# A change to a kernel

A Trainium2 kernel in raw Bass. Each change is traced through the code before it is run; then its result is given, and at the end why.

## The inputs

From the reference program:

~~~python
D_MODEL = 1024
BATCH = 1
SEQ = 1024
DEPTH = 2
QBLOCK = 128
WINDOW = 128
EPS = 1e-6
ROPE_THETA = 10000.0
MLA_HEADS = D_MODEL // 128
MLA_Q_RANK = D_MODEL // 4
MLA_KV_RANK = D_MODEL // 8
MLA_NOPE = 64
MLA_ROPE = 32
MLA_V = 64
SWA_HEADS = D_MODEL // 128
SWA_KV_HEADS = SWA_HEADS // 4
SWA_HEAD_DIM = 64
FOX_HEADS = D_MODEL // 64
FOX_HEAD_DIM = 64
FOX_WIDTH = FOX_HEADS * FOX_HEAD_DIM
FORGET_BIAS_INIT = 2.0
EVEN_WIDTH = MLA_HEADS * MLA_V + SWA_HEADS * SWA_HEAD_DIM
EVEN_SPLITS = (MLA_Q_RANK, MLA_KV_RANK, MLA_ROPE, SWA_HEADS * SWA_HEAD_DIM,
               SWA_KV_HEADS * SWA_HEAD_DIM, SWA_KV_HEADS * SWA_HEAD_DIM, EVEN_WIDTH)
ODD_SPLITS = (FOX_WIDTH, FOX_WIDTH, FOX_WIDTH, FOX_HEADS, FOX_WIDTH)
N_EVEN = (DEPTH + 1) // 2
N_ODD = DEPTH // 2
DEPTH_2 = 1
MIX_WIDTH = D_MODEL
MLSTM_WIDTH = D_MODEL // 2
MLSTM_HEADS = 4
MLSTM_HEAD_DIM = MLSTM_WIDTH // MLSTM_HEADS
CHUNK = 64
CONV_WIDTH = 4
POOL_WIDTH = MIX_WIDTH - MLSTM_WIDTH
MEM_LEN = 256
def setup_inputs(seed=0):
    out = dict(first_inputs(seed))
    for name, value in second_inputs(seed + 1).items():
        if name != "x":
            out[name + "_2"] = value
    return out
def setup_inputs(seed=0):
    import zlib
    import numpy as np
    out = dict(_drawn_inputs(seed))
    spreads = {}
    factors = {'e_g_in': 3.056,
     'e_g_q_a': 8.0,
     'e_g_kv_a': 8.0,
     'e_sinks': 36.514,
     'b_i_2': 64.0,
     'head_norm_g_2': 4.912,
     'router_bias_2': 2.912,
     'ln_moe_b_2': 2.853,
     'o_g_in': 8.0,
     'o_b_f': 5.364,
     'pool_scale_2': 3.677}
    for name, (base, spread) in spreads.items():
        noise = np.random.default_rng([zlib.crc32(name.encode()), seed]).standard_normal(out[name].shape)
        drawn = base * np.exp(spread * noise) if base else spread * noise
        out[name] = __import__('jax').numpy.asarray(drawn.astype(out[name].dtype))
    for name, factor in factors.items():
        out[name] = (out[name] * factor).astype(out[name].dtype)
    return out
~~~

## The kernel

This version passes the check below. Parts that the changes do not touch are left out, as marked.

~~~python
from contextlib import ExitStack
import concourse.bass as bass
from concourse import mybir
F32 = mybir.dt.float32
BF16 = mybir.dt.bfloat16
I32 = mybir.dt.int32
U32 = mybir.dt.uint32
ALU = mybir.AluOpType
ACT = mybir.ActivationFunctionType
AXX = mybir.AxisListType.X
MUL, ADD, SUB, MAX, MIN = ALU.mult, ALU.add, ALU.subtract, ALU.max, ALU.min
S = 1024
D = 1024
NT = 8
NK = 8
# ... lines 16 to 42 left out
KW = 256
class Event:
    def __init__(self, sem, base=0):
        self.sem, self.base, self.n = sem, base, 0
    def block(self, n):
        at = self.n
        self.n += n
        return at
    def again(self, n=0):
        at = self.block(n)
        return Event(self.sem, self.base + at)
class Waits:
    def __init__(self, eng):
        self.eng, self.seen, self.kept = eng, {}, {}
# ... lines 57 to 60 left out
    def wait_ge(self, event, value):
        if value > self.seen.get(id(event), 0):
            self.eng.wait_ge(event.sem, event.base + value)
            self.seen[id(event)] = value
class Chain:
    def __init__(self, eng, sem):
        self.eng, self.sem, self.n = eng, sem, 0
# ... lines 68 to 70 left out
    def done(self):
        self.eng.wait_ge(self.sem, self.n)
def program(nc, x, positions, e_g_in, e_w_in, e_g_q_a, e_w_q_up, e_g_kv_a, e_w_kv_up, e_sinks, e_w_out,
# ... lines 74 to 78 left out
    with ctx:
        def event(name):
            return Event(ctx.enter_context(nc.semaphore(name)))
        vec, act, pe, pool, sync = nc.vector, nc.scalar, nc.tensor, nc.gpsimd, nc.sync
        A = ctx.enter_context(nc.sbuf_tensor("arena", [128, 52920], F32))
        PS = ctx.enter_context(nc.psum_tensor("banks", [128, 4096], F32))
        identb = ctx.enter_context(nc.sbuf_tensor("identb", [128, 128], BF16))
        maskq = ctx.enter_context(nc.sbuf_tensor("maskq", [128, 128], BF16))
# ... lines 87 to 103 left out
        HT = area(32 * KW).rearrange("p (k s) -> p k s", k=8)
        OT = area(32 * KW).rearrange("p (k s) -> p k s", k=8)
        WR = [area(16 * KW) for _ in range(4)]
        X0 = top[0]
        XB = [area(4 * KW) for _ in range(3)]
# ... lines 109 to 113 left out
        def scr(kb, words):
            return SCR[:, int(kb * KW):int(kb * KW) + words]
        def bank(b, n=1):
            return PS[:, 512 * b:512 * (b + n)]
        def cols(buf, t):
            return buf[:, :, 128 * t:128 * t + 128]
        def tiled(buf, k):
            return buf.rearrange("p (k c) -> p k c", k=k)
        st_at = [0]
        def stats(n):
            a = st_at[0]
            st_at[0] += n
            assert st_at[0] <= 528
            return ST[:, a:a + n]
        def mm(o, a, b, start, stop):
            return pe.matmul(o, a, b, start=start, stop=stop)
        def tr(o, a):
            return pe.transpose(o, a, ident)
        d_w = [event(f"weights_{i}_landed") for i in range(4)]
        w_at = {}
        def weights(name, slot, parts):
            d_w[slot].n += 16 * parts
            w_at[name] = (d_w[slot], d_w[slot].n)
            return WR[slot]
# ... lines 138 to 140 left out
        w1 = weights("up", 1, 3)
        wqk, wkv = tiled(w1[:, 0:1536], 2), w1[:, 1536:2560]
        w_g1 = tiled(weights("gates of mla", 2, 1), 8)
        VM = tiled(WR[3], 8)
# ... lines 145 to 166 left out
        V = Waits(vec)
        C = Waits(act)
        P = Waits(pe)
        G = Waits(pool)
        Y = Waits(sync)
        vs = Chain(vec, c_v.sem)
        cs = Chain(act, c_a.sem)
        gs = Chain(pool, event("pool_step").sem)
# ... lines 175 to 185 left out
        def over(*events):
            return [(e, e.n) for e in events]
        def meet(eng, stage):
            for e, n in stage:
                eng.wait_ge(e, n)
# ... lines 191 to 202 left out
        CN = [SCR[:, 2432:2880], SCR[:, 2880:3328]]
        XN = [scr(52, 1024), scr(56, 1024)]
        cosT = tiled(w1[:, 2560:2816], 8)
        sinT = tiled(w1[:, 2816:3072], 8)
        CQT, CKVT, KPT = OT[:, 6:8, :], w1[:, 3072:4096], OT[0:32, 4, :]
# ... lines 208 to 211 left out
        lat_proj, lat_sq, lat_eps, lat_root = event("latents_projected"), event("latents_squared"), event("latents_variance"), event("latents_root")
        lat_normed, lat_turned, lat_out = event("latents_normed"), event("latents_turned"), event("latents_out")
# ... lines 214 to 292 left out
        def turn_tile(src, n, b4=4, b5=5):
# ... lines 294 to 308 left out
        def pe_entry():
            P.wait_ge(d_c, 16)
            for i in range(NT + 2):
# ... lines 312 to 328 left out
                if i >= 2:
# ... lines 330 to 332 left out
                    tb, cn = bank(t % 2), CN[t % 2]
# ... lines 334 to 336 left out
        def act_entry_squares(t):
            C.wait_ge(d_x[t % 3], 16 * (t // 3 + 1))
            C.wait_ge(x_turned, 2 * t - 2)
            act.activation(XN[t % 2], XB[t % 3], ACT.Square, scale=1.0 / 32.0,
                           accum_out=ent[t % 3][:, 0:1]).then_inc(sq_done.sem, 1)
        def act_entry():
            act_entry_squares(0)
            act_entry_squares(1)
            for i in range(NT + 2):
                if i >= 2:
# ... lines 347 to 351 left out
                    act.activation(cn[:, 256:384], lb[:, 256:384], ACT.Square, scale=128.0 ** -0.5,
                                   accum_out=s[:, 1:2]).then_inc(lat_sq.sem, 1)
# ... lines 354 to 363 left out
        def dve_entry_norm(t):
            V.wait_ge(pow_done, t + 1)
            vec.scalar_tensor_tensor(XN[t % 2], XB[t % 3], ent[t % 3][:, 2:3], GN, MUL, MUL).then_inc(xn_done.sem, 1)
        def dve_entry():
# ... lines 368 to 372 left out
            for i in range(NT + 3):
# ... lines 374 to 383 left out
                if i < NT:
                    V.wait_ge(x_turned, 2 * i + 2)
                    vec.tensor_copy(HT[:, 4:8, 128 * i:128 * i + 128], tiled(bank(5), 4)).then_inc(ht_v.sem, 1)
                if i >= 3:
                    t = i - 3
                    tb = bank(t % 2)
                    V.wait_ge(lat_turned, t + 1)
                    vec.tensor_copy(OT[:, 6:8, 128 * t:128 * t + 128], tiled(tb[:, 0:256], 2))
                    vec.tensor_copy(CKVT[:, 128 * t:128 * t + 128], tb[:, 256:384])
                    vec.tensor_copy(KPT[:, 128 * t:128 * t + 128], tb[0:32, 384:512]).then_inc(lat_out.sem, 1)
# ... lines 394 to 397 left out
                if 2 <= i <= NT + 1:
                    t = i - 2
                    lb, cn, s = bank(6 + t % 2), CN[t % 2], an2[t % 3]
                    V.wait_ge(lat_root, t + 1)
# ... lines 402 to 407 left out
        def pool_entry():
# ... lines 409 to 411 left out
            for i in range(NT + 2):
# ... lines 413 to 416 left out
                if i >= 2:
                    s = an2[(i - 2) % 3]
                    G.wait_ge(lat_eps, i - 1)
                    root(s[:, 4:6], s[:, 2:4]).then_inc(lat_root.sem, 1)
        QT8 = tiled(scr(0, 8192), 8)
        KA = [scr(32 + 4 * i, 1024) for i in range(4)]
        QTOK = [scr(48, 1024), scr(52, 1024)]
# ... lines 424 to 430 left out
        queries_over = over(v_out, qt_a, qt_v, kpe_done, q_turned)
        def pe_queries():
            meet(P, entry_over)
            landed(P, "up")
            for i in range(NT + 1):
                if i < NT:
                    P.wait_ge(v_out, i - 1)
                    sb, gb = bank(2 * (i % 2), 2), bank(6 + i % 2)
                    for n in range(2):
                        for k in range(2):
                            mm(sb[:, 512 * n:512 * n + 384], CQT[:, k, 128 * i:128 * i + 128],
                               wqk[:, k, 384 * n:384 * n + 384], k == 0, k == 1)
# ... lines 443 to 450 stand in the diff
                    P.wait_ge(qt_a, t)
                    P.wait_ge(qt_v, t)
                    for half in range(2):
                        tb = bank(4 + half)
                        for j in range(4):
                            h = 4 * half + j
                            m = tr(tb[0:96, 128 * j:128 * j + 128], QTOK[t % 2][:, 96 * h:96 * h + 96])
                        m.then_inc(q_turned.sem, 1)
        def act_queries():
            meet(C, entry_over)
            for i in range(NT + 1):
                if i < NT:
                    C.wait_ge(q_proj, i + 1)
                    C.wait_ge(q_turned, 2 * i - 2)
                    sb, gb, qt = bank(2 * (i % 2), 2), bank(6 + i % 2), QTOK[i % 2]
                    for n in range(2):
                        act.activation(qt[:, 384 * n:384 * n + 384], sb[:, 512 * n:512 * n + 384], ACT.Copy, scale=MSC)
                    act.activation(VM[:, i, :], gb, ACT.Copy, scale=0.5).then_inc(v_out.sem, 1)
                if i >= 1:
                    t = i - 1
                    C.wait_ge(q_turned, 2 * t + 1)
                    act.activation(QT8[0:96, 0:4, 128 * t:128 * t + 128], tiled(bank(4)[0:96, :], 4),
                                   ACT.Copy).then_inc(qt_a.sem, 1)
        def dve_queries():
            meet(V, entry_over)
            for i in range(NT + 1):
                if i < NT:
# ... lines 478 to 480 left out
                    co = cosT[:, i:i + 1, :].to_broadcast([128, 8, 32])
                    s0 = sinT[:, i:i + 1, 0:16].to_broadcast([128, 8, 16])
                    s1 = sinT[:, i:i + 1, 16:32].to_broadcast([128, 8, 16])
# ... lines 484 to 489 left out
                if 1 <= i <= 4:
                    vec.tensor_copy(KA[i - 1][64:96, :], KPT).then_inc(kpe_done.sem, 1)
                if i >= 1:
                    t = i - 1
                    V.wait_ge(q_turned, 2 * t + 2)
                    vec.tensor_copy(QT8[0:96, 4:8, 128 * t:128 * t + 128],
                                    tiled(bank(5)[0:96, :], 4)).then_inc(qt_v.sem, 1)
        at8 = [stats(8) for _ in range(6)]
        s_done, mx_done, ex_done = event("scores"), event("row_max"), event("exponentials")
# ... lines 499 to 633 stand in the diff
            act.activation(GE[u % 2][:, 0:128], src, ACT.Tanh, scale=0.5).then_inc(f_a.sem, 1)
        def dve_gate(dst, src, u, f):
# ... lines 636 to 746 stand in the diff
        SW = [scr(20 + 2 * i, 512) for i in range(4)]
        PW = [scr(28 + 2 * i, 512) for i in range(8)]
        GRS = [tiled(scr(44, 512), 4), tiled(XB[2][:, 512:1024], 4)]
        GRTS = scr(46, 512)
        DM = CST[:, C_DM:C_DM + 256]
# ... lines 752 to 760 left out
        swa_f, swa_fa, swa_g = f_pe.block(50), f_a.block(50), gate_done.block(32)
        swa_over = over(sw_gated, sw_out, f_a, gate_done, sw_turned, sw_pv)
# ... lines 763 to 771 left out
        def pe_swa_unit(unit, b, free):
            P.wait_ge(f_a, swa_fa + free)
            P.wait_ge(gate_done, swa_g + swa_gates(free))
            kind, q, j = unit
# ... lines 776 to 789 left out
            m.then_inc(f_pe.sem, 1)
        def act_swa_unit(unit, b):
            kind, q, j = unit
            C.wait_ge(f_pe, swa_f + SWA_UNITS.index(unit) + 1)
            if kind == "k":
# ... lines 795 to 798 left out
                m.then_inc(f_a.sem, 1)
            elif kind == "v":
                act.activation(VS[:, j, :], bank(b)[:, 0:128], ACT.Copy, scale=0.5).then_inc(f_a.sem, 1)
            elif kind == "q":
                C.wait_ge(ws_done, 8 * (q - 1))
                act.activation(QS[q % 2][:, 512 * j:512 * j + 512], bank(b), ACT.Copy, scale=0.125).then_inc(f_a.sem, 1)
            else:
                act_gate(bank(b)[:, 0:128], 8 * q + j, swa_g + 8 * q + j - 1)
        def dve_swa_unit(unit, b):
            kind, q, j = unit
# ... lines 809 to 819 left out
        def pe_swa():
# ... lines 821 to 824 left out
            for s in range(32 + 3):
                if s < 32:
                    p, t = s // 8, s % 8
                    lo = 128 if t == 0 else 0
                    k0 = 128 * t - 128 + lo
                    sc = bank(0, 2)
                    P.wait_ge(sw_added, s)
                    P.wait_ge(f_a, swa_fa + swa_queries(p))
# ... lines 833 to 852 left out
                if 1 <= s <= 32:
                    i = s - 1
                    k = swa_turn["p", i]
                    tb, sw3 = bank(4 + k % 2), tiled(SW[i % 4], 2)
# ... lines 857 to 872 left out
        def act_swa():
# ... lines 874 to 876 left out
            for s in range(32 + 3):
                if s < 32:
                    lo = 128 if s % 8 == 0 else 0
                    sw3, a8 = tiled(SW[s % 4], 2), at8[s % 6]
                    C.wait_ge(sw_max, s + 1)
                    for h in range(2):
                        act.activation(sw3[:, h, lo:256], sw3[:, h, lo:256], ACT.Exp, bias=a8[:, h:h + 1],
                                       accum_out=a8[:, 4 + h:5 + h])
                    act.activation(a8[:, 2:4], a8[:, 2:4], ACT.Exp).then_inc(sw_exp.sem, 1)
                for unit in swa_steps(s)[:1]:
                    act_swa_unit(unit, swa_bank(unit))
                if 1 <= s <= 32:
                    i = s - 1
                    lo = 128 if i % 8 == 0 else 0
# ... lines 891 to 893 left out
                    act.activation(tiled(PW[i % 8], 2)[:, :, lo:256], tiled(bank(4 + k % 2), 2)[:, :, lo:256],
                                   ACT.Copy).then_inc(sw_out.sem, 1)
                for unit in swa_steps(s)[1:]:
                    act_swa_unit(unit, swa_bank(unit))
                if s >= 6 and s % 4 == 2:
# ... lines 899 to 902 left out
                    act.activation(GRTS, bank(4 + k % 2), ACT.Copy).then_inc(sw_out.sem, 1)
        def dve_swa():
            meet(V, mla_over)
            for s in range(32 + 4):
                if s < 32:
                    p, t = s // 8, s % 8
                    lo = 128 if t == 0 else 0
                    sc, sw3, a8 = bank(0, 2), tiled(SW[s % 4], 2), at8[s % 6]
# ... lines 911 to 922 left out
                    vs(vec.tensor_tensor(a8[:, 2:4], snk[:, 2 * p:2 * p + 2], a8[:, 0:2], SUB))
                    vec.tensor_scalar(a8[:, 0:2], a8[:, 0:2], -1.0, None, MUL).then_inc(sw_max.sem, 1)
                if 1 <= s <= 32:
                    a8 = at8[(s - 1) % 6]
                    V.wait_ge(sw_exp, s)
                    vs(vec.tensor_tensor(a8[:, 4:6], a8[:, 4:6], a8[:, 2:4], ADD))
                    vs.done()
                    vs(vec.reciprocal(a8[:, 6:8], a8[:, 4:6]))
                if 2 <= s <= 33:
                    i = s - 2
                    p, t, a8 = i // 8, i % 8, at8[i % 6]
                    V.wait_ge(gate_done, swa_g + i + 1)
# ... lines 935 to 937 left out
                    vec.tensor_tensor(tiled(GRS[i // 4 % 2][:, i % 4, :], 2), tiled(GT[p % 2][:, t, :], 2),
                                      a8[:, 6:8].rearrange("p (h c) -> p h c", c=1).to_broadcast([128, 2, 64]),
                                      MUL).then_inc(sw_gr.sem, 1)
                if s >= 7 and s % 4 == 3:
                    g = s // 4 - 1
                    V.wait_ge(sw_pv, g + 1)
                    V.wait_ge(sw_out, swa_turn["o", g] + 1)
                    vec.tensor_tensor(OT[:, 4 + g // 2, 512 * (g % 2):512 * (g % 2) + 512], bank(6), GRTS,
                                      MUL).then_inc(sw_gated.sem, 1)
                for unit in swa_steps(s):
                    dve_swa_unit(unit, swa_bank(unit))
# ... lines 949 to 957 stand in the diff
            load_k(w_o1[1], e_w_out[0][:, 512:1024], d_w[0])
        class Step:
            def __init__(self, sq):
                self.eps, self.pow, self.xn = eps_done.block(NT), pow_done.block(NT), xn_done.block(NT)
                self.sq = sq_done.block(NT) if sq else None
                self.turn, self.a, self.v = x_turned.block(2 * NT), ht_a.block(NT), ht_v.block(NT)
                self.proj, self.res = proj_done.block(NT), res_done.block(NT)
        def load_tile(src, t, st):
            d = d_x[t % 3]
            load(XB[t % 3], src[128 * t:128 * t + 128, :], d)
# ... lines 968 to 972 left out
        def act_turned(st, t):
            C.wait_ge(x_turned, st.turn + 2 * t + 1)
            act.activation(HT[:, 0:4, 128 * t:128 * t + 128], tiled(bank(4), 4), ACT.Copy).then_inc(ht_a.sem, 1)
        def dve_turned(st, t):
            V.wait_ge(x_turned, st.turn + 2 * t + 2)
            vec.tensor_copy(HT[:, 4:8, 128 * t:128 * t + 128], tiled(bank(5), 4)).then_inc(ht_v.sem, 1)
        def act_out_squares(st, i, stored):
            C.wait_ge(res_done, st.res + i + 1)
            C.wait_ge(x_turned, st.turn + 2 * i - 2)
            if stored is not None and i >= 2:
                C.wait_ge(d_sn[i % 2], stored[i % 2] + 16 * (i // 2))
            act.activation(XN[i % 2], XB[i % 3], ACT.Square, scale=1.0 / 32.0,
                           accum_out=ent[i % 3][:, 0:1]).then_inc(sq_done.sem, 1)
        def dve_out_sum(st, i, xb):
            buf = XB[i % 3]
            V.wait_ge(proj_done, st.proj + i + 1)
            x_landed(V, xb, i)
            vec.tensor_tensor(buf, buf, bank(2 * (i % 2), 2), ADD).then_inc(res_done.sem, 1)
        def dve_out_norm(st, i, gains):
            s, buf = ent[i % 3], XB[i % 3]
# ... lines 993 to 996 left out
            vec.scalar_tensor_tensor(XN[i % 2], buf, s[:, 2:3], GN_O, MUL, MUL).then_inc(xn_done.sem, 1)
        left_by_pool, right_by_pool, right_by_dve = lat_root, lat_normed, lat_out
        class PairStep:
            def __init__(self, sq, w, right, left, temps, made=0):
                self.eps, self.pow, self.xn = eps_done.block(NT), pow_done.block(NT), xn_done.block(NT)
                self.sq = sq_done.block(NT) if sq else None
                self.scaled = None if sq else sq_done.again(NT)
                self.turn, self.a, self.v = x_turned.block(2 * NT), ht_a.block(NT), ht_v.block(NT)
                self.proj, self.res = proj_done.block(made), res_done.block(NT)
                self.first, n = made // 2, 4 - made // 2
                self.w, self.right, self.lefts = w, [tiled(r, 4) for r in right], [[tiled(e, 4) for e in s3] for s3 in left]
                self.p1, self.u2, self.u4 = temps
                self.made, self.p1_done = lat_proj.again(7 * n), lat_sq.again(n)
                self.passed, self.added = lat_eps.again(5 * n), lat_turned.again(4 * n)
                self.left, self.right_p, self.right_v = left_by_pool.again(n), right_by_pool.again(2), right_by_dve.again(2)
                self.over = [(self.made, 7 * n), (self.p1_done, n), (self.passed, 5 * n), (self.added, 4 * n)]
# ... lines 1013 to 1016 left out
            def bank(self, p, i):
                return bank((7 * (p - self.first) + i) % 4)
# ... lines 1019 to 1047 left out
        def pe_out_pairs(st, names, before, more=None, ahead=None):
# ... lines 1049 to 1079 left out
        def act_pairs_rms(st, before, stored, made=0, ahead=None):
# ... lines 1081 to 1097 left out
        def act_pairs_ln(st, before, xb, ahead=None, between=None):
# ... lines 1099 to 1141 left out
        def dve_pairs_rms(st, names, before, xb, gains, made=0):
# ... lines 1143 to 1263 left out
        MR = [scr(40 + 2 * h, 512) for h in range(2)]
        SU = [scr(44 + 2 * h, 512) for h in range(2)]
# ... lines 1266 to 1268 left out
        NLK = tiled(XB[2][:, 0:128], 8)
# ... lines 1270 to 1281 left out
        kmax_done, kmax_turned, m_known, m_spread = (e.again() for e in (sw_max, sw_turned, sw_added, ws_done))
# ... lines 1283 to 1297 left out
        def sx(g, h, b, lo, n=1):
# ... lines 1299 to 1409 left out
        def pe_quad(n, j, part=0, parts=1):
# ... lines 1411 to 1665 left out
            def largest(b):
                lo = 128 * max(0, b - 4 * g)
                for h in range(2):
                    fox_emptied(V, ("s", u, b, h))
                    s, mr = sx(g, h, b, lo)[:, 0, :], MR[h][:, lo:512]
                    if b == 0:
                        if g == 0:
                            vs(vec.tensor_copy(mr, s))
                            at[h] = vs.n
                        continue
                    if at[h]:
                        vec.wait_ge(vs.sem, at[h])
                    m = vec.tensor_tensor(mr, sx(g, h, 0, 0)[:, 0, :] if g and b == 1 else mr, s, MAX)
                    if b < 4 * g + 3:
                        vs(m)
                        at[h] = vs.n
                    else:
                        m.then_inc(kmax_done.sem, 1)
# ... lines 1684 to 1822 left out
            def __init__(self, order):
                self.order = order
                self.of = {}
                n = {"a": 0, "v": 0}
                for i, (key, eng) in enumerate(order):
                    self.of[key] = (i, eng, n[eng])
                    n[eng] += 1
                self.p, self.a, self.v = f_pe.block(len(order)), f_a.block(n["a"]), f_v.block(n["v"])
            def bank(self, key):
                return bank(6 + self.of[key][0] % 2)
# ... lines 1833 to 1837 left out
            def emptied(self, eng, key):
                _, by, n = self.of[key]
                if by == "a":
                    eng.wait_ge(f_a, self.a + n + 1)
                else:
                    eng.wait_ge(f_v, self.v + n + 1)
# ... lines 1844 to 1852 left out
        GR = scr(29, 1024)
# ... lines 1854 to 1864 left out
        PSC = stats(4)
# ... lines 1866 to 2353 left out
        def dve_layer_stats(s, buf, eps=LN_EPS):
# ... lines 2355 to 2381 left out
        def dve_pairs_ln(st, names, before, gains, stored, per=16):
# ... lines 2383 to 2746 left out
        SIDE, KIND = rt(16), rt(32)
        D12, COL, LO, G12, MXC = rt(16), rt(16), rt(16), rt(16), rt(1)
        TOK, GSL = rt(8), rt(32)
# ... lines 2750 to 3038 left out
        def act_moe():
# ... lines 3040 to 3043 left out
            for x in range(17):
# ... lines 3045 to 3050 left out
                for i in moe_downs(x):
# ... lines 3052 to 3055 left out
                    act.activation(YS[i % 3][:, 0:512], bank((2, 6)[i % 2]), ACT.Identity,
                                   scale=GSL[:, c:c + 1]).then_inc(ys_a.sem, 1)
# ... lines 3058 to 3185 left out
        def act_last():
            for t in range(NT):
                s = lnst[t % 3]
                C.wait_ge(mean_scaled, t + 1)
                act.activation(OTf[t], OTf[t], ACT.Identity, scale=s[:, 15:16], bias=s[:, 16:17]).then_inc(last_norm.sem, 1)
        def dve_last_out(t):
            V.wait_ge(d_g, g_moe + 32)
            V.wait_ge(last_norm, t + 1)
            vec.tensor_tensor(OTf[t], OTf[t], XB[0], MUL).then_inc(last_gain.sem, 1)
            V.wait_ge(last_gain, t + 1)
            vec.tensor_tensor(OTf[t], OTf[t], XB[1], ADD).then_inc(xn_done.sem, 1)
# ... lines 3197 to 3246 left out
        def dve_program():
# ... lines 3248 to 3254 left out
            dve_mixer()
            dve_pairs_ln(out3, ("out 3a", "out 3b"), mix_over, g_out3 + 32, s_out3)
            dve_cross()
            dve_pairs_ln(out4, ("out 4a", "out 4b"), cross_over, g_out4 + 32, s_out4, 32)
            dve_route()
# ... lines 3260 to 3265 stand in the diff
            pool_pairs(out2, out2_names, fox_over, x_out2, pool_rms_root)
            pool_mixer()
            pool_pairs(out3, ("out 3a", "out 3b"), mix_over, x_out3, pool_ln_root)
            pool_cross()
            pool_pairs(out4, ("out 4a", "out 4b"), cross_over, x_out4, pool_ln_root)
# ... lines 3271 to 3276 left out
        for eng in (V, C, P, G, Y):
# ... lines 3278 to 3287 left out
        for eng in (V, C, P, G, Y):
# ... lines 3289 to 3336 left out
~~~

## The check

Each version is built for the chip and then run in the instruction-level simulator with its race detector on. The run must end, and the outputs must be finite and agree with the reference within bounds. A version can fail by a data race, a semaphore race, a deadlock, NaN or inf, wrong values, a read of memory that it has not written, or a refusal by the build. The simulator fills memory that was never written with NaN and refuses most reads of bytes that still belong to an earlier tile. The race detector takes semaphore waits and drains, with what follows from them, as order. Queue order serves between TensorE's matmuls and transposes, except in the row-tile case below; on another engine it does not order a compute instruction's write after an earlier compute instruction's read, whatever the distance. It also counts as data races, when nothing orders them, two engines on one PSUM bank and 32-partition quadrant, reads included; two matmuls from different row tiles of one tiling mode into one bank and quadrant; and two Pool instructions in which different Q7 cores both read or both write the same 16 partitions, the cores being counted from each operand's start partition. A wait on an engine's compute instruction covers its earlier compute instructions. Most reads of SBUF or PSUM bytes last written under another tensor's name are refused, padding included.

## Change 1, to the kernel above

~~~diff
--- before.py
+++ after.py
@@ -443,8 +443,7 @@
                     mm(gb, CKVT[:, 128 * i:128 * i + 128], wkv[:, 512:1024], True, True).then_inc(q_proj.sem, 1)
                 if i == NT:
                     P.wait_ge(v_out, NT)
-                    for j in range(4):
-                        pe_mla_first(j)
+                    pe_mla_first()
                 if i >= 1:
                     t = i - 1
                     P.wait_ge(q_roped, t + 1)
@@ -499,135 +498,6 @@
         p_turned, pt_a, pt_v = event("weights_turned"), event("turned_weights_by_act"), event("turned_weights_by_dve")
         pv_done, gr_done, og_done = event("weighted_values"), event("gates_by_sums"), event("gated")
         f_pe, f_a, gate_done = event("filler_projected"), event("filler_out"), event("gate_ready")
-        class Pairs:
-            def __init__(self, pairs, units, gates, weights, turned_weights, gates_by_sums, gates_turned):
-                self.n = 8 * pairs
-                self.weights, self.PT = weights, turned_weights
-                self.GR, self.GRT = gates_by_sums, gates_turned
-                self.s, self.mx, self.ex = s_done.block(2 * self.n), mx_done.block(2 * self.n), ex_done.block(2 * self.n)
-                self.pv, self.og, self.gr = pv_done.block(2 * pairs), og_done.block(2 * pairs), gr_done.block(self.n)
-                self.turn = {}
-                for i in range(self.n):
-                    for h in range(2):
-                        for c in range(1 + i % 8 // 4):
-                            self.turn["p", i, h, c] = len(self.turn)
-                    if i % 4 == 3:
-                        self.turn["o", i // 4] = len(self.turn)
-                k = len(self.turn)
-                self.t = p_turned.block(k)
-                self.a, self.v = pt_a.block(k // 2), pt_v.block((k + 1) // 2)
-                self.f, self.fa = f_pe.block(units * pairs), f_a.block(units * pairs)
-                self.g = gate_done.block(gates * pairs)
-            def by_act(self, key):
-                return self.turn[key] % 2 == 1
-            def emptied(self, eng, key):
-                k = self.turn[key]
-                if k % 2:
-                    eng.wait_ge(pt_a, self.a + k // 2 + 1)
-                else:
-                    eng.wait_ge(pt_v, self.v + k // 2 + 1)
-            def bank_free(self, key):
-                k = self.turn[key]
-                if k % 2:
-                    P.wait_ge(pt_a, self.a + k // 2)
-                else:
-                    P.wait_ge(pt_v, self.v + k // 2)
-                return bank(4 + k % 2)
-            def turned(self, eng, key):
-                eng.wait_ge(p_turned, self.t + self.turn[key] + 1)
-        def pe_turn(st, i, h):
-            t = i % 8
-            P.wait_ge(ex_done, st.ex + 2 * i + h + 1)
-            for c in range(1 + t // 4):
-                tb = st.bank_free(("p", i, h, c))
-                for j in range(min(4, t + 1 - 4 * c)):
-                    b = 4 * c + j
-                    m = tr(tb[:, 128 * j:128 * j + 128], st.weights(i, h)[:, 128 * b:128 * b + 128])
-                m.then_inc(p_turned.sem, 1)
-        def turned_out(st, eng, i, h):
-            t, m = i % 8, i % 4
-            for c in range(1 + t // 4):
-                key = ("p", i, h, c)
-                if st.by_act(key) == (eng is C):
-                    w = min(4, t + 1 - 4 * c)
-                    st.turned(eng, key)
-                    eng.wait_ge(pv_done, st.pv + i // 4)
-                    yield st.PT[h][:, 4 * c:4 * c + w, 128 * m:128 * m + 128], tiled(bank(4 + st.turn[key] % 2)[:, 0:128 * w], w)
-        def pe_pairs(st, scores, values, filler):
-            for s in range(st.n + 2):
-                if s < st.n:
-                    scores(s)
-                if s >= 2 and (s - 2) % 4 == 3:
-                    g = (s - 2) // 4
-                    p, last = g // 2, 4 * (g % 2) + 3
-                    P.wait_ge(og_done, st.og + g)
-                    for i in range(4 * g, 4 * g + 4):
-                        for h in range(2):
-                            for c in range(1 + i % 8 // 4):
-                                st.emptied(P, ("p", i, h, c))
-                    for b in range(last + 1):
-                        lo = 128 * max(0, b - last + 3)
-                        for h in range(2):
-                            m = mm(bank(6)[64 * h:64 * h + 64, lo:512], values(p, h, b), st.PT[h][:, b, lo:512], b == 0, b == last)
-                    m.then_inc(pv_done.sem, 1)
-                if 1 <= s <= st.n:
-                    pe_turn(st, s - 1, 0)
-                filler(s)
-                if 1 <= s <= st.n:
-                    pe_turn(st, s - 1, 1)
-                    if s % 4 == 0:
-                        g = s // 4 - 1
-                        P.wait_ge(gr_done, st.gr + s)
-                        tb = st.bank_free(("o", g))
-                        for m_ in range(4):
-                            m = tr(tb[:, 128 * m_:128 * m_ + 128], st.GR[:, m_, :])
-                        m.then_inc(p_turned.sem, 1)
-        def act_pairs(st, exponentials, filler):
-            for s in range(st.n + 1):
-                if s < st.n:
-                    exponentials(s)
-                if s >= 1:
-                    for dst, src in turned_out(st, C, s - 1, 0):
-                        act.activation(dst, src, ACT.Copy).then_inc(pt_a.sem, 1)
-                filler(s)
-                if s >= 1:
-                    for dst, src in turned_out(st, C, s - 1, 1):
-                        act.activation(dst, src, ACT.Copy).then_inc(pt_a.sem, 1)
-                    if s % 4 == 0 and st.by_act(("o", s // 4 - 1)):
-                        st.turned(C, ("o", s // 4 - 1))
-                        C.wait_ge(og_done, st.og + s // 4 - 1)
-                        act.activation(st.GRT, bank(5), ACT.Copy).then_inc(pt_a.sem, 1)
-        def dve_pairs(st, largest, gate, gate_ready, filler):
-            for s in range(st.n + 2):
-                if s < st.n:
-                    largest(s)
-                if 1 <= s <= st.n:
-                    i = s - 1
-                    p, t, a8 = i // 8, i % 8, at8[i % 6]
-                    V.wait_ge(ex_done, st.ex + 2 * i + 2)
-                    vs(vec.reciprocal(a8[:, 4:6], a8[:, 2:4]))
-                    V.wait_ge(gate_done, gate_ready(p, t))
-                    if i >= 4:
-                        st.turned(V, ("o", i // 4 - 1))
-                    vs.done()
-                    vec.tensor_tensor(tiled(st.GR[:, i % 4, :], 2), tiled(gate(p, t), 2),
-                                      a8[:, 4:6].rearrange("p (h c) -> p h c", c=1).to_broadcast([128, 2, 64]),
-                                      MUL).then_inc(gr_done.sem, 1)
-                if s >= 2 and (s - 2) % 4 == 3:
-                    g = (s - 2) // 4
-                    V.wait_ge(pv_done, st.pv + g + 1)
-                    st.emptied(V, ("o", g))
-                    vec.tensor_tensor(OT[:, g // 2, 512 * (g % 2):512 * (g % 2) + 512], bank(6), st.GRT, MUL).then_inc(og_done.sem, 1)
-                if 1 <= s <= st.n:
-                    for h in range(2):
-                        for dst, src in turned_out(st, V, s - 1, h):
-                            vec.tensor_copy(dst, src).then_inc(pt_v.sem, 1)
-                    if s % 4 == 0 and not st.by_act(("o", s // 4 - 1)):
-                        st.turned(V, ("o", s // 4 - 1))
-                        V.wait_ge(og_done, st.og + s // 4 - 1)
-                        vec.tensor_copy(st.GRT, bank(4)).then_inc(pt_v.sem, 1)
-                filler(s)
-        OG = [stats(128) for _ in range(2)]
         GE = [XB[2][:, 0:256], XB[2][:, 256:512]]
         def act_gate(src, u, free):
             C.wait_ge(gate_done, free)
@@ -636,111 +506,254 @@
             V.wait_ge(f_a, f)
             vec.scalar_tensor_tensor(dst, GE[u % 2][:, 0:128], 1.0, src, ADD, MUL).then_inc(gate_done.sem, 1)
         GT = [tiled(XB[0], 8), tiled(XB[1], 8)]
-        PM = [scr(48, 1024), scr(52, 1024), scr(56, 1024)]
-        mla = Pairs(4, 10, 8, lambda i, h: PM[(2 * i + h) % 3], [tiled(WR[0], 8), tiled(A[:, 12288:16384], 8)],
-                    tiled(XB[2][:, 512:1024], 4), w1[:, 2560:3072])
-        mla_over = over(og_done, pt_a, pt_v, f_a, gate_done, p_turned, pv_done)
-        MLA_BANKS = (6, 7, 0, 1)
-        MLA_UNITS = [("g", 0), ("g", 1), ("k", 0), ("g", 2), ("k", 1)] + [("g", t) for t in range(3, 8)]
-        MLA_STEPS = ((0,), (1,), (2, 3), (4, 5), (6,), (7,), (8,), (9,))
-        def mla_bank(q, u):
-            if q == 0:
-                return bank(MLA_BANKS[u % 4])
-            return bank(6 if MLA_UNITS[u][0] == "k" else 7)
-        def mla_gates(u):
-            return len([x for x in MLA_UNITS[:max(u, 0)] if x[0] == "g"])
-        def pe_mla_unit(q, u):
-            kind, n = MLA_UNITS[u]
-            if kind == "k":
-                m = mm(mla_bank(q, u), wkv[:, 128 * q:128 * q + 128], CKVT[:, 512 * n:512 * n + 512], True, True)
-            else:
+        def strip(buf, g, b, lo, n=1):
+            if b < 4 * g:
+                return tiled(buf[:, 512 * b:512 * (b + n)], n)[:, :, lo:512]
+            d = b - 4 * g
+            at = 2048 * g + 512 * d - 64 * d * (d - 1)
+            return tiled(buf[:, at + lo - 128 * d:at + 512 - 128 * d], 1)
+        def strips(u):
+            if u % 2:
+                return [(0, 2, 0), (2, 2, 0), (4, 1, 0), (5, 1, 128), (6, 1, 256), (7, 1, 384)]
+            return [(b, 1, 128 * b) for b in range(4)]
+        def strips_before(u, h=0):
+            return sum(2 * len(strips(v)) for v in range(u)) + h * len(strips(u))
+        SM = [[scr(48 + 5 * h, 1280) for h in range(2)], [WR[0], A[:, 12288:16384]]]
+        MRM = [XB[0][:, 512 * h:512 * h + 512] for h in range(2)]
+        SUM = [XB[1][:, 512 * h:512 * h + 512] for h in range(2)]
+        DC = XB[2][:, 0:512]
+        GXM = [XB[2][:, 512:1024], scr(58, 512)]
+        ONEM = A[:, 12288 + 3328:12288 + 3392]
+        MXM = stats(8)
+        MLA = 8
+        mla_place = {("k", 0, 0): 0, ("k", 0, 1): 1}
+        for u in range(MLA):
+            for b in range(4 * (u % 2) + 4):
+                for h in range(2):
+                    mla_place["s", u, b, h] = len(mla_place)
+            if u:
+                mla_place["d", u - 1] = len(mla_place)
+            if u in (0, 2, 4):
+                for n in range(2):
+                    mla_place["k", u // 2 + 1, n] = len(mla_place)
+        mla_place["d", 7] = len(mla_place)
+        ml_made, ml_out_a, ml_max, ml_turned, ml_known = s_done, ex_done, mx_done, p_turned, gr_done
+        ml_exp, ml_moved, ml_pv, ml_gated = pt_a, pt_v, pv_done, og_done
+        ml_spread, ml_sum = lat_turned.again(16), lat_root.again(16)
+        ones_made = lat_out.again(1)
+        for e, n in ((ml_made, len(mla_place)), (ml_out_a, len(mla_place)), (ml_max, 16), (ml_turned, 16), (ml_known, 16), (ml_exp, 80),
+                     (ml_moved, 80), (ml_pv, 8), (ml_gated, 8), (f_pe, 8), (f_a, 8), (gate_done, 8)):
+            e.block(n)
+        mla_over = over(ml_made, ml_out_a, ml_max, ml_turned, ml_known, ml_exp, ml_moved, ml_pv, ml_gated, f_pe, f_a, gate_done)
+        mla_over += [(ml_spread, 16), (ml_sum, 16)]
+        def mla_bank(key):
+            return bank(mla_place[key] % 4)
+        def mla_free(key):
+            P.wait_ge(ml_out_a, mla_place[key] - 3)
+            return mla_bank(key)
+        def mla_made(eng, key):
+            eng.wait_ge(ml_made, mla_place[key] + 1)
+        def mla_emptied(eng, key):
+            eng.wait_ge(ml_out_a, mla_place[key] + 1)
+        def pe_mla_keys(q, n):
+            mm(mla_free(("k", q, n)), wkv[:, 128 * q:128 * q + 128], CKVT[:, 512 * n:512 * n + 512], True,
+               True).then_inc(ml_made.sem, 1)
+        def pe_mla_gate(u, part):
+            p, n = u // 2, u % 2
+            if part == 0:
                 landed(P, "gates of mla")
-                for k in range(NK):
-                    m = mm(mla_bank(q, u)[:, 0:128], HT[:, k, 128 * n:128 * n + 128], w_g1[:, k, 128 * q:128 * q + 128],
-                           k == 0, k == 7)
-            m.then_inc(f_pe.sem, 1)
-        def pe_mla_first(u):
-            P.wait_ge(f_a, mla.fa + u - 3)
-            P.wait_ge(gate_done, mla.g + mla_gates(u - 3))
-            pe_mla_unit(0, u)
-        def pe_mla_filler(s):
-            q = s // 8 + 1
-            if q > 3:
-                return
-            for u in MLA_STEPS[s % 8]:
-                if MLA_UNITS[u][0] == "k":
-                    P.wait_ge(f_a, mla.fa + 10 * q + u)
-                    P.wait_ge(og_done, mla.og + 2 * (q - 1))
-                else:
-                    P.wait_ge(f_a, mla.fa + 10 * q + (u - 1 if u in (3, 5) else u))
-                    P.wait_ge(gate_done, mla.g + 8 * q + mla_gates(u))
-                pe_mla_unit(q, u)
-        def act_mla_unit(q, u):
-            C.wait_ge(f_pe, mla.f + 10 * q + u + 1)
-            zb = mla_bank(q, u)
-            kind, n = MLA_UNITS[u]
-            if kind == "k":
-                C.wait_ge(s_done, mla.s + 16 * (q - 1))
+                P.wait_ge(f_a, u)
+            for k in range(4 * part, 4 * part + 4):
+                m = mm(bank(7), w_g1[:, k, 128 * p:128 * p + 128], HT[:, k, 512 * n:512 * n + 512], k == 0, k == 7)
+            if part:
+                m.then_inc(f_pe.sem, 1)
+        def pe_mla_scores(u):
+            p, g = u // 2, u % 2
+            mla_emptied(P, ("k", p, 1))
+            for b in range(4 * g + 4):
+                lo = 128 * max(0, b - 4 * g)
                 for h in range(2):
-                    m = act.activation(KA[2 * (q % 2) + h][0:64, 512 * n:512 * n + 512], zb[64 * h:64 * h + 64, :], ACT.Copy)
-                m.then_inc(f_a.sem, 1)
-            else:
-                act_gate(zb[:, 0:128], 8 * q + n, mla.g + 8 * q + n - 1)
-        def act_mla_filler(s):
-            if s < 24:
-                for u in MLA_STEPS[s % 8]:
-                    act_mla_unit(s // 8 + 1, u)
-        def dve_mla_unit(q, u):
-            kind, n = MLA_UNITS[u]
-            if kind == "g":
-                dve_gate(GT[q % 2][:, n, :], mla_bank(q, u)[:, 0:128], 8 * q + n, mla.fa + 10 * q + u + 1)
-        def dve_mla_filler(s):
-            if s < 24:
-                for u in MLA_STEPS[s % 8]:
-                    dve_mla_unit(s // 8 + 1, u)
-        def pe_mla_scores(s):
-            p, t = s // 8, s % 8
-            n = 128 * (t + 1)
-            P.wait_ge(f_a, mla.fa + 10 * p + 5)
+                    sb = mla_free(("s", u, b, h))
+                    m = mm(sb[:, lo:512], KA[2 * (p % 2) + h][0:96, 128 * b:128 * b + 128],
+                           QT8[0:96, 2 * p + h, 512 * g + lo:512 * g + 512], True, b < 4 * g)
+                    if b >= 4 * g:
+                        m = mm(sb[:, lo:lo + 128], maskq[:, :], identb[:, :], False, True)
+                    m.then_inc(ml_made.sem, 1)
+        def pe_mla_turn_largest(u):
             for h in range(2):
-                P.wait_ge(ex_done, mla.ex + 2 * s - 1 + h)
-                sc = bank(2 * h, 2)
-                for b in range(0, n, 512):
-                    w = min(512, n - b)
-                    mm(sc[:, b:b + w], QT8[0:96, 2 * p + h, 128 * t:128 * t + 128], KA[2 * (p % 2) + h][0:96, b:b + w], True,
-                       b + w != n)
-                mm(sc[:, n - 128:n], identb[:, :], maskq[:, :], False, True).then_inc(s_done.sem, 1)
+                P.wait_ge(ml_max, 2 * u + h + 1)
+                if u:
+                    P.wait_ge(ml_moved, strips_before(u - 1, h) + len(strips(u - 1)))
+                for j in range(4):
+                    m = tr(bank(4 + h)[:, 128 * j:128 * j + 128], MRM[h][:, 128 * j:128 * j + 128])
+                m.then_inc(ml_turned.sem, 1)
+        def pe_mla_spread(u):
+            for h in range(2):
+                P.wait_ge(ml_known, 2 * u + h + 1)
+                for j in range(4):
+                    m = tr(bank(4 + h)[:, 128 * j:128 * j + 128], MXM[:, 4 * h + j:4 * h + j + 1].to_broadcast([128, 128]))
+                m.then_inc(ml_spread.sem, 1)
+        def pe_mla_values(u):
+            p, g = u // 2, u % 2
+            last = 4 * g + 3
+            P.wait_ge(ml_exp, strips_before(u + 1))
+            P.wait_ge(ml_gated, u)
+            for b in range(last + 1):
+                lo = 128 * max(0, b - 4 * g)
+                for h in range(2):
+                    m = mm(bank(6)[64 * h:64 * h + 64, lo:512], VM[:, b, 64 * (2 * p + h):64 * (2 * p + h) + 64],
+                           strip(SM[g][h], g, b, lo)[:, 0, :], b == 0, b == last)
+            m.then_inc(ml_pv.sem, 1)
+        def pe_mla_sums(u):
+            db = mla_free(("d", u))
+            P.wait_ge(ones_made, 1)
+            for h in range(2):
+                P.wait_ge(ml_sum, 2 * u + h + 1)
+                m = mm(db[64 * h:64 * h + 64, :], ONEM, SUM[h], True, True)
+            m.then_inc(ml_made.sem, 1)
+        def pe_mla_first():
+            for n in range(2):
+                pe_mla_keys(0, n)
+            pe_mla_gate(0, 0)
         def pe_mla():
-            for u in range(4, 10):
-                pe_mla_first(u)
             meet(P, queries_over)
-            P.wait_ge(f_a, mla.fa + 9)
-            P.wait_ge(gate_done, mla.g + 7)
-            pe_pairs(mla, pe_mla_scores, lambda p, h, b: VM[:, b, 64 * (2 * p + h):64 * (2 * p + h) + 64], pe_mla_filler)
-        def act_mla_exponentials(s):
-            n, a8 = 128 * (s % 8 + 1), at8[s % 6]
+            for u in range(MLA):
+                pe_mla_scores(u)
+                if u:
+                    pe_mla_gate(u, 0)
+                pe_mla_turn_largest(u)
+                if u:
+                    pe_mla_values(u - 1)
+                    pe_mla_sums(u - 1)
+                pe_mla_spread(u)
+                pe_mla_gate(u, 1)
+                if u in (0, 2, 4):
+                    for n in range(2):
+                        pe_mla_keys(u // 2 + 1, n)
+            pe_mla_values(7)
+            pe_mla_sums(7)
+        def act_mla_keys(q, n):
+            mla_made(C, ("k", q, n))
+            zb = mla_bank(("k", q, n))
             for h in range(2):
-                C.wait_ge(mx_done, mla.mx + 2 * s + h + 1)
-                if 2 * s + h >= 3:
-                    i, h_ = divmod(2 * s + h - 3, 2)
-                    mla.turned(C, ("p", i, h_, i % 8 // 4))
-                act.activation(mla.weights(s, h)[:, 0:n], bank(2 * h, 2)[:, 0:n], ACT.Exp, bias=a8[:, h:h + 1],
-                               accum_out=a8[:, 2 + h:3 + h]).then_inc(ex_done.sem, 1)
+                m = act.activation(KA[2 * (q % 2) + h][0:64, 512 * n:512 * n + 512], zb[64 * h:64 * h + 64, :], ACT.Copy)
+            m.then_inc(ml_out_a.sem, 1)
+        def act_mla_sums(u):
+            mla_made(C, ("d", u))
+            C.wait_ge(ml_gated, u)
+            act.activation(DC, mla_bank(("d", u)), ACT.Copy).then_inc(ml_out_a.sem, 1)
+        def act_mla_gate(u):
+            p, n = u // 2, u % 2
+            C.wait_ge(f_pe, u + 1)
+            C.wait_ge(gate_done, u - 1)
+            act.activation(GXM[n], bank(7), ACT.Tanh, scale=0.5)
+            act.activation(OT[:, p, 512 * n:512 * n + 512], bank(7), ACT.Copy).then_inc(f_a.sem, 1)
         def act_mla():
             meet(C, queries_over)
-            for u in range(10):
-                act_mla_unit(0, u)
-            act_pairs(mla, act_mla_exponentials, act_mla_filler)
-        def dve_mla_largest(s):
-            n, a8 = 128 * (s % 8 + 1), at8[s % 6]
-            for h in range(2):
-                V.wait_ge(s_done, mla.s + 2 * s + h + 1)
-                vec.tensor_reduce(a8[:, h:h + 1], bank(2 * h, 2)[:, 0:n], AXX, MAX, negate=True).then_inc(mx_done.sem, 1)
+            for n in range(2):
+                act_mla_keys(0, n)
+            for u in range(MLA):
+                g = u % 2
+                for b in range(4 * g + 4):
+                    lo = 128 * max(0, b - 4 * g)
+                    for h in range(2):
+                        mla_made(C, ("s", u, b, h))
+                        C.wait_ge(ml_pv, u - 1)
+                        C.wait_ge(ml_sum, 2 * u - 2)
+                        act.activation(strip(SM[g][h], g, b, lo)[:, 0, :], mla_bank(("s", u, b, h))[:, lo:512],
+                                       ACT.Copy).then_inc(ml_out_a.sem, 1)
+                if u:
+                    act_mla_sums(u - 1)
+                for h in range(2):
+                    for i, (b, n, lo) in enumerate(strips(u)):
+                        C.wait_ge(ml_moved, strips_before(u, h) + i + 1)
+                        w = strip(SM[g][h], g, b, lo, n)
+                        act.activation(w, w, ACT.Exp).then_inc(ml_exp.sem, 1)
+                act_mla_gate(u)
+                if u in (0, 2, 4):
+                    for n in range(2):
+                        act_mla_keys(u // 2 + 1, n)
+            act_mla_sums(7)
+        def dve_mla_largest(u):
+            g, at = u % 2, [0, 0]
+            for b in range(4 * g + 4):
+                lo = 128 * max(0, b - 4 * g)
+                for h in range(2):
+                    mla_emptied(V, ("s", u, b, h))
+                    s, mr = strip(SM[g][h], g, b, lo)[:, 0, :], MRM[h][:, lo:512]
+                    if b == 0:
+                        if g == 0:
+                            vs(vec.tensor_copy(mr, s))
+                            at[h] = vs.n
+                        continue
+                    if at[h]:
+                        vec.wait_ge(vs.sem, at[h])
+                    m = vec.tensor_tensor(mr, strip(SM[g][h], g, 0, 0)[:, 0, :] if g and b == 1 else mr, s, MAX)
+                    if b < 4 * g + 3:
+                        vs(m)
+                        at[h] = vs.n
+                    else:
+                        m.then_inc(ml_max.sem, 1)
+        def dve_mla_gate(u):
+            p, n = u // 2, u % 2
+            z = OT[:, p, 512 * n:512 * n + 512]
+            V.wait_ge(f_a, u + 1)
+            vec.scalar_tensor_tensor(z, GXM[n], 1.0, z, ADD, MUL).then_inc(gate_done.sem, 1)
+        def dve_mla_out(u):
+            p, g = u // 2, u % 2
+            o = OT[:, p, 512 * g:512 * g + 512]
+            mla_emptied(V, ("d", u))
+            vs(vec.reciprocal(DC, DC))
+            V.wait_ge(gate_done, u + 1)
+            vs.done()
+            vs(vec.tensor_tensor(o, o, DC, MUL))
+            V.wait_ge(ml_pv, u + 1)
+            vs.done()
+            vec.tensor_tensor(o, o, bank(6), MUL).then_inc(ml_gated.sem, 1)
         def dve_mla():
             meet(V, queries_over)
-            for u in range(10):
-                dve_mla_unit(0, u)
-            dve_pairs(mla, dve_mla_largest, lambda p, t: GT[p % 2][:, t, :], lambda p, t: mla.g + 8 * p + t + 1, dve_mla_filler)
+            vec.memset(ONEM, 1.0).then_inc(ones_made.sem, 1)
+            for u in range(MLA):
+                g = u % 2
+                dve_mla_largest(u)
+                if u:
+                    dve_mla_gate(u - 1)
+                for h in range(2):
+                    V.wait_ge(ml_turned, 2 * u + h + 1)
+                    vec.tensor_reduce(MXM[:, 4 * h:4 * h + 4], tiled(bank(4 + h), 4), AXX, MAX,
+                                      negate=True).then_inc(ml_known.sem, 1)
+                for h in range(2):
+                    V.wait_ge(ml_spread, 2 * u + h + 1)
+                    for b, n, lo in strips(u):
+                        w = strip(SM[g][h], g, b, lo, n)
+                        vec.tensor_tensor(w, w, tiled(bank(4 + h)[:, lo:512], 1).to_broadcast([128, n, 512 - lo]),
+                                          ADD).then_inc(ml_moved.sem, 1)
+                if u:
+                    dve_mla_out(u - 1)
+            dve_mla_gate(7)
+            dve_mla_out(7)
+        def pool_mla():
+            meet(G, queries_over)
+            for u in range(MLA):
+                g = u % 2
+                for h in range(2):
+                    for i, (b, n, lo) in enumerate(strips(u)):
+                        G.wait_ge(ml_exp, strips_before(u, h) + i + 1)
+                        if i == 0 and u:
+                            mla_made(G, ("d", u - 1))
+                        for c in range(b, b + n):
+                            s, su = strip(SM[g][h], g, c, lo)[:, 0, :], SUM[h][:, lo:512]
+                            if c == 0:
+                                if g == 0:
+                                    gs(pool.tensor_copy(su, s))
+                                continue
+                            if c > 1 or g == 0:
+                                gs.done()
+                            m = pool.tensor_tensor(su, strip(SM[g][h], g, 0, 0)[:, 0, :] if g and c == 1 else su, s, ADD)
+                            if c < 4 * g + 3:
+                                gs(m)
+                            else:
+                                m.then_inc(ml_sum.sem, 1)
         KS = [scr(0, 1024), scr(4, 1024)]
         VS = tiled(scr(8, 1024), 8)
         QS = [scr(12, 1024), scr(16, 1024)]
@@ -949,9 +962,11 @@
         def sp_window():
             wi = e_w_in[0]
             Y.wait_ge(f_pe, swa_f)
+            mla_made(Y, ("k", 3, 1))
             load_k(w_skv, wi[:, 928:1184], d_w[1])
             load_k(w_g2, wi[:, 1696:2208], d_w[2])
-            Y.wait_ge(pv_done, mla.pv + 8)
+            Y.wait_ge(ml_pv, 8)
+            Y.wait_ge(ml_sum, 16)
             load_k(w_sq, wi[:, 416:928], d_w[0])
             load_k(w_o1[0], e_w_out[0][:, 0:512], d_w[3])
             Y.wait_ge(f_pe, swa_f + swa_queries(3))
@@ -3260,6 +3275,7 @@
             dve_moe()
         def pool_program():
             pool_entry()
+            pool_mla()
             pool_pairs(out1, ("out 1a", "out 1b"), swa_over, x_out1, pool_rms_root)
             pool_fox()
             pool_rms_root(out2, 0)
~~~

### Trace

1. The hunks, in order.
   - `pe_queries` calls `pe_mla_first()` once instead of four times.
   - `Pairs`, its helpers and `OG` go.
   - The MLA block is rewritten: transposed scores go to banks 0-3 by `mla_place % 4`, maxima to banks 4/5, values to bank 6, gates to bank 7. Strips sit in `SM`, with `MRM`/`SUM`/`DC`/`GXM` in `XB` and scratch, and `ONEM` in the arena. Fresh events are renamed, and `lat_turned`, `lat_root` and `lat_out` are extended with `again`.
   - `pool_mla` is new.
   - `sp_window` waits change.
   - `pool_program` calls `pool_mla()`.

2. Places against issue order. Keys (0,0) and (0,1) take places 0 and 1. Unit 0 takes 2..9 and keys of pair 1 take 10, 11. Unit 1 takes 12..27, `("d",0)` takes 28, and unit 2 starts at 29. PE issues scores(u), then sums(u-1), then keys, which is the same order. ACT increments `ml_out_a` for copies, `act_mla_sums(u-1)`, keys, also the same. The total is 8 + 96 + 8 = 112, as blocked. `mla_free` waits for `place - 3`, which is exactly the emptying of place - 4 in that bank. Count and order agree.

3. Does `pe_mla_first` overwrite query banks? It follows `P.wait_ge(v_out, NT)`. Banks 0/1 last held tile 6, whose `q_roped` was waited on in the previous trip, and bank 7 held `gb` of tile 7, emptied by `v_out`. The half gate group in bank 7 stays open, but nothing else starts a matmul in bank 7 before part 1. The Trainium skill's PSUM page says a `first_mm` clears bits only in its own bank and written quadrants, so the group survives.

4. Scores. `KA` as stationary and `QT8` as moving give keys on partitions. The mask becomes `mm(.., maskq, identb)`, that is maskq[q,k] at out[k,q], on columns `lo:lo+128` with lo = 128(b-4g): the diagonal block. Stop flags and strides fit.

5. Strip geometry. For g=0 the offsets for d=0..3 are 0, 512, 896, 1152, with widths 512, 384, 256, 128, ending at 1280. `scr(48)` ends at 53 KB, `scr(53)` at 58, and `GXM[1]` ends at 60, where `XN[1]` also ended. For g=1 the end is 2048 + 1280 = 3328, exactly where `ONEM` begins. `strips` has 4 or 6 entries, so 2·(4·4 + 4·6) = 80 for `ml_exp` and `ml_moved`. No overlap appears.

6. Is `SM[g]` rewritten while unit u-2 is read? ACT waits `ml_pv >= u-1` (values of u-2) and `ml_sum >= 2u-2` (Pool sums of u-2). For u=2 that is 1 and 2. DVE's use precedes `ml_exp`. DVE's move writes over strips that its own maxima read; `ml_max` → PE turn → `ml_turned` → `ml_known` → `ml_spread` orders them. QTOK under `SM[0]` is closed by `queries_over` with `q_turned`.

7. Maxima. For g=0, block 0 is copied and later blocks wait on `vs.sem` at `at[h]`. For g=1, block 1 writes the max of strips 0 and 1, so every column of `MRM` is written before the transposes. Rewriting `MRM` in the next unit follows DVE's wait on `ml_turned`. `MXM` is rewritten only after `ml_spread` of the previous unit. Banks 4/5 at turn(u): `ml_moved >= strips_before(u-1,h)+len`; for u=1, h=0 that is 4 and for h=1 it is 8, which covers DVE's reads. Spread waits for `ml_known`. The DVE add reads one PSUM input, legal by the Trainium skill's PSUM page.

8. Pool sums. Unit 0: a copy, then adds with `gs.done()` before each, and the last increments `ml_sum`. Unit 1: block 0 is skipped, block 1 writes strip 0 + strip 1 without `done`. Could that race the previous unit's `SUM`? `mla_made(G, ("d", u-1))` at i == 0 follows PE's read, which itself waited for `ml_sum`; both the old write and the old read are covered. All operands are SBUF from partition 0, legal for Pool, and the cores own the same partitions throughout.

9. Denominator and output. `ONEM` is memset after `queries_over` (its bytes carried query latents) and waited on by `ones_made`. The matmul fills rows 0-63 and 64-127. `DC` is rewritten only after `ml_gated >= u`. `dve_mla_out` takes `vs.done()` before each dependent product, and `gate_done` for `o`. Bank 6 is refilled after `ml_gated >= u`. The gate is (tanh(z/2)+1)z, with 0.5 already in `VM`. `GXM[n]` reuse waits `gate_done >= u-1`; bank 7 reuse waits `f_a >= u`.

10. Deadlock? At u=1 PE needs `f_a >= 1`, given by ACT after unit 0's exponentials, which need spread(0), issued earlier. values(0) needs 8 exponentials, all before ACT's unit 1. ACT's sums(0) needs PE after turn(1), which needs only DVE's maxima of unit 1. At u=2, values(1) needs `ml_gated >= 1` from DVE at the end of its unit 1, whose inputs precede. At the end, values(7) needs `ml_gated >= 7`, from DVE's unit 7. No cycle closes.

11. KA reuse. keys(2) are copied at the end of unit 2, onto KA[0:2], read last by unit 1; `mla_made(C, ("k",2,0))` covers those earlier PE reads.

12. DMA. is followed by: `w_skv` overwrites part of `wkv`; `mla_made(Y, ("k",3,1))` is the last reader. Gates are covered by `f_pe >= 8`. `WR[0]` and `VM` wait for `ml_pv >= 8` and `ml_sum >= 16`, the last readers.

13. Extended semaphores. `again` starts at the event's present count; the blocks for the entry are in left-out lines, and later `PairStep` code needs the same counts. `mla_over` carries `ml_spread` and `ml_sum`. The start of `act_swa`, which must keep `GE` off `DC`, is left out, as are any further uses of removed names.

14. Weighing: no fault follows from the printed lines. The riskiest new access is the in-place reuse of `SM[g]`, closed by `C.wait_ge(ml_pv, u - 1)` and `C.wait_ge(ml_sum, 2 * u - 2)`. The forecast is a pass.

Verdict before the run: it passes the check (chance of passing: 80 in 100).

### Result

The version passed the check. It also gave the right result on a Trainium2 chip.

## Why change 1 passed

A near version deadlocked:

~~~text
DeadlockException: Deadlock detected!
simulate(): machine quiescent with 61 timeline(s) still parked — deadlock:
  core 0 I-10286: parked on SemWait { wait: SyncWait { sync_type: semaphore, id: 164, ant_name: Some("window_scores"), wait_mode: sem_ge_imm, wait_value: Some(33), wait_reg: None }, receive_overhead_ns: 7 }
  core 0 I-15357: parked on SemWait { wait: SyncWait { sync_type: semaphore, id: 149, ant_name: Some("turned_weights_by_act"), wait_mode: sem_ge_imm, wait_value: Some(1), wait_reg: None }, receive_overhead_ns: 35 }
[cut]
~~~

From that version to this one (the hunks that bear on the fault; 7 others are left out):

~~~diff
--- before.py
+++ after.py
@@ -538,25 +538,25 @@
                     mla_place["k", u // 2 + 1, n] = len(mla_place)
         mla_place["d", 7] = len(mla_place)
-        m_made, m_out_a, m_max, m_turned, m_known = s_done, ex_done, mx_done, p_turned, gr_done
-        m_exp, m_moved, m_pv, m_gated = pt_a, pt_v, pv_done, og_done
-        m_spread, m_sum = lat_turned.again(16), lat_root.again(16)
+        ml_made, ml_out_a, ml_max, ml_turned, ml_known = s_done, ex_done, mx_done, p_turned, gr_done
+        ml_exp, ml_moved, ml_pv, ml_gated = pt_a, pt_v, pv_done, og_done
+        ml_spread, ml_sum = lat_turned.again(16), lat_root.again(16)
         ones_made = lat_out.again(1)
-        for e, n in ((m_made, len(mla_place)), (m_out_a, len(mla_place)), (m_max, 16), (m_turned, 16), (m_known, 16), (m_exp, 80),
-                     (m_moved, 80), (m_pv, 8), (m_gated, 8), (f_pe, 8), (f_a, 8), (gate_done, 8)):
+        for e, n in ((ml_made, len(mla_place)), (ml_out_a, len(mla_place)), (ml_max, 16), (ml_turned, 16), (ml_known, 16), (ml_exp, 80),
+                     (ml_moved, 80), (ml_pv, 8), (ml_gated, 8), (f_pe, 8), (f_a, 8), (gate_done, 8)):
             e.block(n)
-        mla_over = over(m_made, m_out_a, m_max, m_turned, m_known, m_exp, m_moved, m_pv, m_gated, f_pe, f_a, gate_done)
-        mla_over += [(m_spread, 16), (m_sum, 16)]
+        mla_over = over(ml_made, ml_out_a, ml_max, ml_turned, ml_known, ml_exp, ml_moved, ml_pv, ml_gated, f_pe, f_a, gate_done)
+        mla_over += [(ml_spread, 16), (ml_sum, 16)]
         def mla_bank(key):
             return bank(mla_place[key] % 4)
         def mla_free(key):
-            P.wait_ge(m_out_a, mla_place[key] - 3)
+            P.wait_ge(ml_out_a, mla_place[key] - 3)
             return mla_bank(key)
         def mla_made(eng, key):
-            eng.wait_ge(m_made, mla_place[key] + 1)
+            eng.wait_ge(ml_made, mla_place[key] + 1)
         def mla_emptied(eng, key):
-            eng.wait_ge(m_out_a, mla_place[key] + 1)
+            eng.wait_ge(ml_out_a, mla_place[key] + 1)
         def pe_mla_keys(q, n):
             mm(mla_free(("k", q, n)), wkv[:, 128 * q:128 * q + 128], CKVT[:, 512 * n:512 * n + 512], True,
-               True).then_inc(m_made.sem, 1)
+               True).then_inc(ml_made.sem, 1)
         def pe_mla_gate(u, part):
             p, n = u // 2, u % 2
@@ -579,24 +579,24 @@
                     if b >= 4 * g:
                         m = mm(sb[:, lo:lo + 128], maskq[:, :], identb[:, :], False, True)
-                    m.then_inc(m_made.sem, 1)
+                    m.then_inc(ml_made.sem, 1)
         def pe_mla_turn_largest(u):
             for h in range(2):
-                P.wait_ge(m_max, 2 * u + h + 1)
+                P.wait_ge(ml_max, 2 * u + h + 1)
                 if u:
-                    P.wait_ge(m_moved, strips_before(u - 1, h) + len(strips(u - 1)))
+                    P.wait_ge(ml_moved, strips_before(u - 1, h) + len(strips(u - 1)))
                 for j in range(4):
                     m = tr(bank(4 + h)[:, 128 * j:128 * j + 128], MRM[h][:, 128 * j:128 * j + 128])
-                m.then_inc(m_turned.sem, 1)
+                m.then_inc(ml_turned.sem, 1)
         def pe_mla_spread(u):
             for h in range(2):
-                P.wait_ge(m_known, 2 * u + h + 1)
+                P.wait_ge(ml_known, 2 * u + h + 1)
                 for j in range(4):
                     m = tr(bank(4 + h)[:, 128 * j:128 * j + 128], MXM[:, 4 * h + j:4 * h + j + 1].to_broadcast([128, 128]))
-                m.then_inc(m_spread.sem, 1)
+                m.then_inc(ml_spread.sem, 1)
         def pe_mla_values(u):
             p, g = u // 2, u % 2
             last = 4 * g + 3
-            P.wait_ge(m_exp, strips_before(u + 1))
-            P.wait_ge(m_gated, u)
+            P.wait_ge(ml_exp, strips_before(u + 1))
+            P.wait_ge(ml_gated, u)
             for b in range(last + 1):
                 lo = 128 * max(0, b - 4 * g)
@@ -720,13 +720,13 @@
                     dve_mla_gate(u - 1)
                 for h in range(2):
-                    V.wait_ge(m_turned, 2 * u + h + 1)
+                    V.wait_ge(ml_turned, 2 * u + h + 1)
                     vec.tensor_reduce(MXM[:, 4 * h:4 * h + 4], tiled(bank(4 + h), 4), AXX, MAX,
-                                      negate=True).then_inc(m_known.sem, 1)
+                                      negate=True).then_inc(ml_known.sem, 1)
                 for h in range(2):
-                    V.wait_ge(m_spread, 2 * u + h + 1)
+                    V.wait_ge(ml_spread, 2 * u + h + 1)
                     for b, n, lo in strips(u):
                         w = strip(SM[g][h], g, b, lo, n)
                         vec.tensor_tensor(w, w, tiled(bank(4 + h)[:, lo:512], 1).to_broadcast([128, n, 512 - lo]),
-                                          ADD).then_inc(m_moved.sem, 1)
+                                          ADD).then_inc(ml_moved.sem, 1)
                 if u:
                     dve_mla_out(u - 1)
@@ -739,5 +739,5 @@
                 for h in range(2):
                     for i, (b, n, lo) in enumerate(strips(u)):
-                        G.wait_ge(m_exp, strips_before(u, h) + i + 1)
+                        G.wait_ge(ml_exp, strips_before(u, h) + i + 1)
                         if i == 0 and u:
                             mla_made(G, ("d", u - 1))
~~~

The easiest break is a name. `program` is one function, and the unit functions read its variables when called, after the definitions. Further on, the passing kernel has `kmax_done, kmax_turned, m_known, m_spread = (e.again() for e in (sw_max, sw_turned, sw_added, ws_done))`. The near version also used `m_known` and `m_spread` for the new MLA events, so its `pe_mla_spread` and `dve_mla` got the later events. Their bases are the counts that `sw_added` and `ws_done` had blocked by then, and `Waits.wait_ge` adds `event.base`.

The first MLA value, 1, therefore becomes base + 1. The message shows `window_scores` awaited at 33, which is 32 + 1. That the semaphore belongs to one of these two events is likely; its defining line is left out. DVE's two increments of `m_known` in unit 0 went to the semaphore of the rebound `m_known` as well, too few to reach such a value. With the spread not done, no `m_exp` increment comes: `turned_weights_by_act` at 1 is likely Pool's first `G.wait_ge` in `pool_mla`.

The `ml_` names, as in `ml_made, ml_out_a, ml_max, ml_turned, ml_known = s_done, ex_done, mx_done, p_turned, gr_done` and `ml_spread, ml_sum = lat_turned.again(16), lat_root.again(16)`, are not rebound in any printed line. The rule is Python's late binding, taken from the code.

The trace in hindsight. The forecast was right. Step 10 looked for a wait cycle, but no step asked whether a new event name is assigned again later; the near version failed exactly there, so the pass rested on an unexamined point.

Step 10 is false in "which needs only DVE's maxima of unit 1": the turn of unit 1 also waits for `ml_moved` at 4 and 8, and on PE follows `pe_mla_gate(1, 0)` with `f_a` at 1. No cycle follows.

Recounted and right: 8 + 96 + 8 = 112 places, 80 moves, strip end 1280, `ONEM` at 3328.

Step 13 left the entry counts and `act_swa` open, and step 9's "query latents" rests on unseen layout; the run and chip result settle that these do no harm.

To carry over. When a change adds event names inside one large function whose nested functions run later, search the rest of that function for another assignment to each name, because every closure will use the last one.
